# A change to a kernel

A Trainium2 kernel in raw Bass. Each change is traced through the code before it is run; then its result is given, and at the end why.

## The inputs

From the reference program:

~~~python
D_MODEL = 1024
BATCH = 1
SEQ = 256
DEPTH = 2
N_MIXERS = 2
SB_HEADS = 16
SB_HEAD_DIM = D_MODEL // SB_HEADS
SB_BLOCK = 128
RET_HEADS = 4
RET_QK_DIM = D_MODEL // RET_HEADS
RET_V_DIM = 2 * D_MODEL // RET_HEADS
RET_CHUNK = 128
ROPE_BASE = 10000.0
MLP_HIDDEN = 4 * D_MODEL
RMS_EPS = 1e-6
GN_EPS = 1e-6
N_SB_LAYERS = (DEPTH + N_MIXERS - 1) // N_MIXERS
N_RET_LAYERS = DEPTH // N_MIXERS
F32 = jnp.float32
DEPTH_2 = 1
N_META = 16
BLOCK = 128
PAD = BLOCK - N_META
EPS = 1e-6
NEG_INF = -1e30
H_A = 8
DK_A = 128
DV_A = 128
CONV_K = 4
CHUNK = 64
H_B = 8
DH_B = 128
FORGET_BIAS = 2.0
N_KEYS = 128
N_EXPERTS = N_KEYS * N_KEYS
H_P = 8
D_QP = 256
TOPK = 16
PEER_BLOCK = 256
A_QK = H_A * DK_A
A_V = H_A * DV_A
B_W = H_B * DH_B
BRANCH_W = A_V
CONV_CH = 2 * A_QK + A_V
IN_SIZES = (CONV_CH, A_V, H_A, H_A, 3 * B_W, H_B, 2 * D_MODEL)
IN_COLS = 2 * A_QK + 2 * A_V + 2 * H_A + 3 * B_W + H_B + 2 * D_MODEL
_drawn_inputs = setup_inputs
def setup_inputs(seed=0):
    out = dict(first_inputs(seed))
    for name, value in second_inputs(seed + 1).items():
        if name != "x":
            out[name + "_2"] = value
    return out
def setup_inputs(seed=0):
    import zlib
    import numpy as np
    out = dict(_drawn_inputs(seed))
    spreads = {}
    factors = {'norm_mix_2': 4.606,
     'o_norm_a_2': 8.0,
     'q_norm_b_2': 8.0,
     'k_norm_b_2': 8.0,
     'f_bias_2': 4.861,
     'norm_ffn_2': 8.0,
     'peer_wq_2': 4.04,
     'peer_sub_keys_2': 3.98,
     'expert_u_2': 4.446,
     'expert_v_2': 4.003}
    for name, (base, spread) in spreads.items():
        noise = np.random.default_rng([zlib.crc32(name.encode()), seed]).standard_normal(out[name].shape)
        drawn = base * np.exp(spread * noise) if base else spread * noise
        out[name] = jnp.asarray(drawn.astype(out[name].dtype))
    for name, factor in factors.items():
        out[name] = (out[name] * factor).astype(out[name].dtype)
    return out
~~~

## The kernel

This version passes the check below. Parts that the changes do not touch are left out, as marked.

~~~python
from contextlib import ExitStack
import numpy as np
import concourse.bass as bass
from concourse import mybir
F32 = mybir.dt.float32
F32R = mybir.dt.float32r
I32 = mybir.dt.int32
U32 = mybir.dt.uint32
ALU = mybir.AluOpType
ACT = mybir.ActivationFunctionType
AX = mybir.AxisListType.X
P = 128
D = 1024
KD = D // P
S = 256
NT = S // P
META = 16
SM = META + S
# ... lines 19 to 21 left out
H2, DH = 8, 128
# ... lines 23 to 29 left out
SLOTS = 2
PARTS = 2
# ... lines 32 to 43 left out
AT_ONCE = ("ident", "ones", "from_here", "g_mix0", "g_mix1", "g_mlp0", "g_mlp1", "g_mixer", "g_peer_cols")
# ... lines 45 to 59 left out
    at = np.cumsum([0, CONV_CH, D, H2, H2, CONV_CH, H2, 2 * D])
# ... lines 61 to 76 left out
    where, at = {}, 0
# ... lines 78 to 81 left out
def shape_constants():
# ... lines 83 to 85 left out
    c["ones"] = np.ones((P, P))
    c["from_here"] = (p >= f)
    before = (p < f)
    c["sb_keep"] = np.concatenate([before, np.ones((P, P)), before], 1)
# ... lines 90 to 128 left out
        self.sem, self.start, self.total = nc.alloc_semaphore(name), {}, 0
# ... lines 130 to 132 left out
    def at(self, stage, k):
        return self.start[stage] + k
class Steps:
    def __init__(self, nc, name):
        self.sem, self.n = nc.alloc_semaphore(name), 0
# ... lines 138 to 143 left out
        self.name, self.first, self.n = name, first, n
COLS = (("mlp_up0", 16), ("ret_qk", 8), ("mlp_up1", 16), ("conv", 12), ("branch_b", 4), ("queries", 8))
STREAM = (("sb_v", 4), ("sb_qk", 8), ("sb_out", 4), ("mlp_up0", 16), ("mlp_down0", 16), ("ret_qk", 8), ("ret_vg", 16),
          ("ret_out", 8), ("mlp_up1", 16), ("mlp_down1", 16), ("conv", 12), ("fa_qkv", 12), ("delta_z", 4),
          ("gates", 8), ("branch_a", 4), ("branch_b", 4), ("mix_out", 4), ("queries", 8))
N_BLOCKS = sum(n for _, n in STREAM)
# ... lines 150 to 157 left out
CONV_FILLS = range(0, 3)
DELTA_POINTS = ([i for i in range(26) if i not in (2, 12, 16, 18, 25)], [0, 1, 3, 4, 5, 6, 7, 8, 11, 14, 17, 20, 21, 22, 23, 24])
FILL_AT = {(g, p): len(CONV_FILLS) + sum(len(x) for x in DELTA_POINTS[:g]) + i for g in range(2) for i, p in enumerate(DELTA_POINTS[g])}
BETWEEN_FILLS = range(40, 48)
BRANCH_FILLS = range(48, 56)
PUT = ("ret_qk",)
# ... lines 164 to 182 left out
class Program:
# ... lines 184 to 196 left out
        for name, (rows, at, n) in self.where[group].items():
            self.C[name] = t[0:rows, at:at + n]
        return t
    def memory(self):
        nc = self.nc
        self.top = self.most = (nc.sbuf_base + 63) // 32 * 32
        self.C = {}
# ... lines 204 to 206 left out
        self.w_hi = [self.place(f"weights_hi{s}", [P, BLK], F32R) for s in range(SLOTS)]
        self.w_lo = [self.place(f"weights_lo{s}", [P, BLK], F32R) for s in range(SLOTS)]
# ... lines 209 to 224 left out
        self.t_now = self.place_constants("now")
# ... lines 226 to 251 left out
        self.ret_qk = self.place("ret_qk", [P, 16, S])
# ... lines 253 to 281 left out
        at = self.top
# ... lines 283 to 298 left out
        at = self.top
        self.fa_sq = self.place("fa_sq", [P, 2, H2, SM])
        after_sq, self.top = self.top, at
        self.branch = [[self.place(f"branch_{n}0", [P, KD, S], F32R) for n in ("hi", "lo")]]
        self.top = max(self.top, after_sq, after_delta)
        at = self.top
        self.branch.append([self.place(f"branch_{n}1", [P, KD, SM], F32R) for n in ("hi", "lo")])
# ... lines 306 to 327 left out
        self.index = self.place("index", [P, UNITS, TOPK], I32)
# ... lines 329 to 342 left out
    def signals(self):
# ... lines 344 to 355 left out
        self.lo_made = nc.alloc_semaphore("block_lo_made")
# ... lines 357 to 360 left out
        self.st, at = {}, 0
# ... lines 362 to 364 left out
        self.freed_v, self.freed_a = s("cols_banks_freed_by_vector"), s("cols_banks_freed_by_scalar")
        self.cols_done_v, self.cols_done_a = s("cols_made_by_vector"), s("cols_made_by_scalar")
        for name, n in COLS:
            if name != "branch_b":
                self.freed_a.plan(name, n // 2 if name in PUT else n)
            if name in PUT or name == "queries":
                self.freed_v.plan(name, n // 2 if name in PUT else n)
            if name in ("mlp_up0", "mlp_up1", "conv", "branch_b"):
# ... lines 373 to 401 left out
        self.turned, self.turned_hi, self.turned_lo = s("pieces_turned"), s("pieces_hi_made"), s("pieces_lo_made")
# ... lines 403 to 406 left out
        (self.sb_log, self.sb_kept, self.sb_capped, self.sb_out_hi) = (
            nc.alloc_semaphore("sb_" + n) for n in ("log_made", "kept", "capped", "out_hi"))
# ... lines 409 to 418 left out
        (self.small_hi_made, self.small_lo_made, self.small_done, self.lam_exp_b, self.lam_exp_a, self.lam_y, self.lam_soft,
         self.lam_cum, self.lam_eg, self.lam_tail, self.lam_ready, self.tok_turned, self.tok_ready) = (
            nc.alloc_semaphore(n) for n in (
# ... lines 422 to 445 left out
        self.branch_lo = nc.alloc_semaphore("branch_lo_made")
# ... lines 447 to 451 left out
        (self.indexed, self.neg_top, self.gate_exp, self.dots, self.gelu, self.coefs, self.diags, self.added, self.final) = (
            nc.alloc_semaphore(n) for n in ("indices", "neg_top", "gate_exp", "dots", "gelu", "coefs", "diagonals", "rows_added",
# ... lines 454 to 456 left out
    def bank(self, b, width=BANK):
        return self.psum[:, b * BANK:b * BANK + width]
    def banks(self, first, n, width=BANK):
        return self.psum[:, first * BANK:(first + n) * BANK].rearrange("p (b n) -> p b n", b=n)[:, :, 0:width]
    def sync_blocks(self):
        w, own = self.ins["weights"], N_BLOCKS - AHEAD
        for b in range(own):
# ... lines 464 to 467 left out
            if b >= SLOTS:
                self.sp.wait_ge(self.lo_made, PARTS * (b - SLOTS + 1))
# ... lines 470 to 480 left out
    def scalar_split(self, b):
        if b >= N_BLOCKS:
            return
        n = BLK // PARTS
# ... lines 485 to 488 left out
        for p in range(PARTS):
            f = slice(p * n, (p + 1) * n)
            self.act.activation(self.w_hi[b % SLOTS][:, f], raw[:, f], ACT.Copy).then_inc(self.hi_made, 1)
    def vector_split(self, b):
        if b >= N_BLOCKS:
            return
        n = BLK // PARTS
        for p in range(PARTS):
            f = slice(p * n, (p + 1) * n)
            self.dve.wait_ge(self.hi_made, PARTS * b + p + 1)
            self.dve.tensor_tensor(self.w_lo[b % SLOTS][:, f], self.landing(b)[0][:, f], self.w_hi[b % SLOTS][:, f],
                                   ALU.subtract).then_inc(self.lo_made, 1)
    def vector_split_rest(self, b):
        f = slice(BLK // PARTS, BLK)
        self.dve.wait_ge(self.hi_made, PARTS * (b + 1))
        self.dve.tensor_tensor(self.w_lo[b % SLOTS][:, f], self.landing(b)[0][:, f], self.w_hi[b % SLOTS][:, f],
                               ALU.subtract).then_inc(self.lo_made, PARTS)
    def gpsimd_split_first(self, b):
        f = slice(0, BLK // PARTS)
        self.pool.wait_ge(self.hi_made, PARTS * b + 1)
        self.pool.tensor_tensor(self.w_lo[b % SLOTS][:, f], self.landing(b)[0][:, f], self.w_hi[b % SLOTS][:, f],
                                ALU.subtract).then_inc(self.lo_by_pool, 1)
    def product(self, out, w, x, first, last):
        (wh, wl), (xh, xl) = w, x
        self.pe.matmul(out, wh, xh, start=first, stop=False)
        self.pe.matmul(out, wh, xl, start=False, stop=False)
        return self.pe.matmul(out, wl, xh, start=False, stop=last)
    def cols_freed(self, name, s):
# ... lines 517 to 523 stand in the diff
            b = st.first + s
            pe.wait_ge(self.lo_made, PARTS * (b + 1))
            if s >= 4:
# ... lines 527 to 533 stand in the diff
                        pe.wait_ge(self.turned_lo.sem, self.turned_lo.at(turned, k + 1))
                    mm = self.product(out[:, sub, :], [y[:, k, f] for y in w],
                                      (xh[:, k, 0:width], xl[:, k, 0:width]), k == 0, k == KD - 1)
            mm.then_inc(self.blocks_read, 1)
    def cols_bank(self, name, s, width):
        if width > S:
            return self.banks(2 * (s % 4), 2, width)
        return self.bank(COLS_BANKS.get(name, 0) + s % 4).rearrange("p (two n) -> p two n", two=2)
    def rows_bank(self, name, u, t):
        return self.bank(ROWS_BANKS.get(name, 4) + 2 * (u % 2) + t)
    def tensor_rows(self, name, n_k, x, turned=None, ready=None, between=None):
        pe, st, halves = self.pe, self.st[name], HALVES[name]
        per_half = n_k // ROWS_K
        for u in range(halves):
            for kb in range(per_half):
                b = st.first + u * per_half + kb
                last = u == halves - 1 and kb == per_half - 1
                if between and (u, kb) == (1, 2):
                    between()
                if last and turned:
                    pe.wait_ge(self.rows_done.sem, self.rows_done.at(name, NT * u))
                    for k in range(KD // 2):
                        for t in range(NT):
                            tr = self.turn_h(turned, k, t)
                        tr.then_inc(self.turned.sem, 1)
                pe.wait_ge(self.lo_made, PARTS * (b + 1))
                if ready and u == 0:
                    pe.wait_ge(*ready(kb))
                w = [y[b % SLOTS][:, :].rearrange("p (k n) -> p k n", k=ROWS_K) for y in (self.w_hi, self.w_lo)]
                for t in range(NT):
                    if kb == 0 and u >= 2:
                        pe.wait_ge(self.rows_done.sem, self.rows_done.at(name, NT * (u - 2) + t + 1))
                    for k in range(ROWS_K):
                        kk = kb * ROWS_K + k
                        mm = self.product(self.rows_bank(name, u, t), [y[:, kk, t * P:(t + 1) * P] for y in x],
# ... lines 569 to 603 left out
    def scalar_rows(self, name, turned=None, gain=None):
        st = self.st[name]
# ... lines 606 to 611 left out
    def vector_rows(self, name, n_k, evac, turned=None, gain=None):
        st, halves = self.st[name], HALVES[name]
# ... lines 614 to 640 left out
    def scalar_turned(self, name, gain, k0, k1):
        for k in range(k0, k1):
            self.act.wait_ge(self.turned.sem, self.turned.at(name, k + 1))
            self.act.activation(self.x[0][:, k, 0:S], self.turned_bank(name, k), ACT.Copy, scale=gain[:, k:k + 1]).then_inc(self.turned_hi.sem, 1)
    def vector_turned(self, name, gain, k0, k1):
        for k in range(k0, k1):
# ... lines 647 to 655 left out
    def scalar_put(self, name, dst, width):
        st = self.st[name]
        for s in range(st.n):
            self.act.wait_ge(self.blocks_read, st.first + s + 1)
            self.scalar_split(st.first + s + SLOTS)
            if s % 2 == 1:
                self.act.activation(dst[:, 2 * s:2 * s + 2, :], self.cols_bank(name, s, width), ACT.Copy).then_inc(self.freed_a.sem, 1)
    def vector_put(self, name, dst, width):
        st = self.st[name]
        for s in range(st.n):
            self.dve.wait_ge(self.blocks_read, st.first + s + 1)
            self.vector_split(st.first + s + SLOTS)
            if s % 2 == 0:
                self.dve.tensor_copy(dst[:, 2 * s:2 * s + 2, :], self.cols_bank(name, s, width)).then_inc(self.freed_v.sem, 1)
# ... lines 670 to 708 left out
    def tensor_stick(self):
# ... lines 710 to 717 left out
        for t in range(NT):
            mm = pe.matmul(self.bank(0)[:, t * P:(t + 1) * P], self.C["ones"][:, :], self.diag_root[t][:, :], start=True, stop=True)
# ... lines 720 to 741 left out
    def tensor_stick_block(self, i, part):
        pe, sub, key = self.pe, part % 2, part // 2
        b = self.st["sb_qk"].first + 2 * i + key
        if sub == 0:
            pe.wait_ge(self.lo_made, PARTS * (b + 1))
            if i:
                pe.wait_ge(self.sb_put_k if key else self.sb_put_q, i)
        w = [y[b % SLOTS][:, :].rearrange("p (k n) -> p k n", k=KD) for y in (self.w_hi, self.w_lo)]
        f = slice(sub * P, (sub + 1) * P)
        out = self.bank(4 + key)[:, sub * S:(sub + 1) * S]
        for k in range(KD):
            mm = self.product(out, [y[:, k, f] for y in w], [y[:, k, 0:S] for y in self.x], k == 0, k == KD - 1)
        if sub:
            mm.then_inc(self.blocks_read, 1)
    def tensor_stick_out(self, kb, part):
        pe, t, u = self.pe, part % 2, part // 2
        b = self.st["sb_out"].first + 2 * kb + u
        if t == 0:
            pe.wait_ge(self.lo_made, PARTS * (b + 1))
# ... lines 761 to 765 left out
        w = [y[b % SLOTS][:, :].rearrange("p (k n) -> p k n", k=ROWS_K) for y in (self.w_hi, self.w_lo)]
        for k in range(ROWS_K):
# ... lines 768 to 770 left out
            mm = self.product(self.rows_bank("sb_out", u, t), [y[:, kk, t * P:(t + 1) * P] for y in self.sb_o],
# ... lines 772 to 791 left out
    def tensor_stick_sums(self, c):
# ... lines 793 to 796 left out
        for j in range(2):
            L = self.bank(2 * b + j)
            pe.matmul(L[:, 0:S], self.C["from_here"][:, :], self.sb_sp[:, b, j, 0:S], start=True, stop=False)
            pe.matmul(L[:, P:S], self.C["ones"][:, :], self.sb_sp[:, b, j, S:384], start=False, stop=True)
# ... lines 801 to 957 left out
    def scalar_mlp(self, i):
        act, up = self.act, f"mlp_up{i}"
        self.scalar_squares(f"mlp{i}", self.junk_a[:, :])
        st = self.st[up]
        for s in range(st.n):
# ... lines 963 to 966 left out
            act.activation(self.mlp_relu[:, s % 2], self.cols_bank(up, s, S), ACT.Relu).then_inc(self.freed_a.sem, 1)
            act.wait_ge(self.freed_a.sem, self.freed_a.at(up, s + 1))
# ... lines 969 to 973 left out
    def vector_mlp(self, i):
        dve, up = self.dve, f"mlp_up{i}"
        self.vector_squares(f"mlp{i}", self.junk_v[:, :])
        st = self.st[up]
        for s in range(st.n):
            self.vector_split(st.first + s + SLOTS)
            dve.wait_ge(self.freed_a.sem, self.freed_a.at(up, s + 1))
            self.v_step.of(dve.tensor_tensor(self.mlp_sq[:, s % 2], self.mlp_relu[:, s % 2], self.mlp_relu[:, s % 2], ALU.mult))
            dve.wait_ge(self.v_step.sem, self.v_step.n)
            dve.wait_ge(self.cols_done_a.sem, self.cols_done_a.at(up, s + 1))
            dve.tensor_tensor(self.mlp[1][:, 2 * s:2 * s + 2, :], self.mlp_sq[:, s % 2], self.mlp[0][:, 2 * s:2 * s + 2, :],
                              ALU.subtract).then_inc(self.cols_done_v.sem, 1)
        self.vector_inverse(f"mlp{i}")
        dve.wait_ge(self.inverse_ready, i + 1)
        if i == 0:
            self.vector_rows("mlp_down0", HID // P, self.add_scaled_to_h, "ret", self.C["g_mix1"])
        else:
            self.vector_last_rows()
    def head_columns(self, hd):
        return slice(hd * RET_V, (hd + 1) * RET_V)
    def tensor_retention(self):
        pe = self.pe
        self.tensor_cols("ret_qk", self.x, S, "ret", 0, 2)
        self.tensor_diag_ready("ret")
        for t in range(NT):
            mm = pe.matmul(self.bank(4)[:, t * P:(t + 1) * P], self.C["ones"][:, :], self.diag_root[t][:, :], start=True, stop=True)
# ... lines 1000 to 1009 stand in the diff
            self.tensor_retention_rows(hd, 1)
            self.tensor_retention_values(hd)
        pe.wait_ge(self.ret_v_put, RET_H * NT)
        pe.wait_ge(self.ret_g_put, RET_H * NT)
        for kb in range(RET_H):
            for u in range(2):
                if kb == 1 and u == 0:
                    self.tensor_retention_turn(RET_H - 1)
                for t in range(NT):
                    self.tensor_retention_out(kb, u, t)
        self.tensor_turn_rest("ret_out", "mlp1")
    def tensor_retention_rows(self, hd, gate):
        pe, put = self.pe, self.ret_g_put if gate else self.ret_v_put
        for kb in range(2):
            b = self.st["ret_vg"].first + 4 * hd + 2 * gate + kb
            pe.wait_ge(self.lo_made, PARTS * (b + 1))
            w = [y[b % SLOTS][:, :].rearrange("p (k n) -> p k n", k=ROWS_K) for y in (self.w_hi, self.w_lo)]
            for t in range(NT):
                if kb == 0 and hd:
                    pe.wait_ge(put, NT * (hd - 1) + t + 1)
                for k in range(ROWS_K):
                    kk = kb * ROWS_K + k
                    mm = self.product(self.bank(4 + 2 * gate + t), [y[:, kk, t * P:(t + 1) * P] for y in self.x], [y[:, k, :] for y in w],
                                      kk == 0, kk == KD - 1)
            mm.then_inc(self.blocks_read, 1)
    def tensor_retention_scores(self, hd):
        pe, qk, b = self.pe, self.ret_qk, self.bank(hd % 2)
# ... lines 1037 to 1064 left out
    def tensor_retention_out(self, kb, u, t):
        pe = self.pe
        b = self.st["ret_out"].first + 2 * kb + u
        if t == 0:
            pe.wait_ge(self.lo_made, PARTS * (b + 1))
            pe.wait_ge(self.turned_lo.sem, self.turned_lo.at("ret_out", 2 * (kb + 1)))
        w = [y[b % SLOTS][:, :].rearrange("p (k n) -> p k n", k=ROWS_K) for y in (self.w_hi, self.w_lo)]
        for k in range(ROWS_K):
            kk = kb * ROWS_K + k
            mm = self.product(self.rows_bank("ret_out", u, t), [y[:, kk, t * P:(t + 1) * P] for y in self.ret_o], [y[:, k, :] for y in w],
# ... lines 1075 to 1081 left out
    def scalar_retention(self):
# ... lines 1083 to 1085 left out
        self.scalar_put("ret_qk", self.ret_qk, S)
        for hd in range(RET_H):
# ... lines 1088 to 1109 left out
    def vector_rotate(self, key, pair):
        dve, step, o = self.dve, self.v_step, 8 * key + 4 * pair
        for b in range(2):
            dve.wait_ge(*self.cols_freed("ret_qk", o // 2 + b))
        both = self.ret_qk[:, o:o + 4, :].rearrange("p (h two) n -> p h two n", two=2)
# ... lines 1115 to 1127 left out
    def vector_retention(self):
        dve, st, vg, out = self.dve, self.st["ret_qk"], self.st["ret_vg"].first, self.st["ret_out"].first
        self.vector_squares("ret", self.junk_v[:, :])
        self.vector_diag("ret", self.rstd)
        for s in range(st.n):
            dve.wait_ge(self.blocks_read, st.first + s + 1)
            self.vector_split(st.first + s + SLOTS)
            if s % 2 == 0:
                dve.tensor_copy(self.ret_qk[:, 2 * s:2 * s + 2, :], self.cols_bank("ret_qk", s, S)).then_inc(self.freed_v.sem, 1)
# ... lines 1137 to 1143 left out
        for hd in range(RET_H):
# ... lines 1145 to 1215 left out
        dve, st = self.dve, self.st["mlp_down1"]
# ... lines 1217 to 1250 left out
        act, st = self.act, self.st["mlp_down1"]
# ... lines 1252 to 1267 left out
        act.activation(self.small[0][:, :, :], self.C["small"].rearrange("p (k n) -> p k n", k=KD), ACT.Copy).then_inc(self.small_hi_made, 1)
        self.scalar_split(st.first + st.n - 1 + SLOTS)
    def gpsimd_between(self):
        pool = self.pool
        for name, roots, sums, made in (("mixer", self.mixer_root, self.mixer_sum, self.mixer_sums), ("final", self.rstd, self.final_sum, self.final_sums)):
            pool.wait_ge(made, 1)
            pool.tensor_tensor(roots[:, 0:NT], sums[:, 0:NT], self.power[:, :].to_broadcast([P, NT]), ALU.pow).then_inc(self.rooted.sem, NT)
    def mixer_piece(self, k):
        return self.bank(4 + k // 2)[:, k % 2 * S:(k % 2 + 1) * S]
    def piece_scaled(self, k):
        return self.junk_v[:, k % 4 * S:(k % 4 + 1) * S]
    def meta_scaled(self):
        return self.junk_v[:, 0:KD * META].rearrange("p (k n) -> p k n", k=KD)
    def tensor_mixer_pieces(self, pieces):
        for k in pieces:
            for t in range(NT):
                tr = self.pe.transpose(self.mixer_piece(k)[:, t * P:(t + 1) * P], self.hg[:, t, k * P:(k + 1) * P], self.C["ident"][:, :])
        tr.then_inc(self.turned.sem, 1)
    def tensor_mixer_first(self):
        pe = self.pe
        pe.wait_ge(self.meta_normed, 1)
        pe.wait_ge(self.gained, 2)
        for k in range(KD):
            tr = pe.transpose(self.bank(0)[:, k * META:(k + 1) * META], self.meta_rows[:, k * P:(k + 1) * P], self.C["ident"][0:META, 0:META])
        tr.then_inc(self.turned.sem, 1)
# ... lines 1293 to 1304 stand in the diff
        for k in range(KD):
            self.act.wait_ge(self.pieces_scaled, k + 2)
            self.act.activation(self.x[0][:, k, META:SM], self.piece_scaled(k), ACT.Copy).then_inc(self.turned_hi.sem, 1)
    def vector_mixer_norm(self):
        dve = self.dve
        dve.wait_ge(self.turned_hi.sem, self.turned_hi.at("mixer", 1))
        dve.tensor_tensor(self.x[1][:, :, 0:META], self.meta_scaled(), self.x[0][:, :, 0:META], ALU.subtract).then_inc(self.turned_lo.sem, 1)
        dve.wait_ge(self.small_hi_made, 1)
        dve.tensor_tensor(self.small[1][:, :, :], self.C["small"].rearrange("p (k n) -> p k n", k=KD), self.small[0][:, :, :],
                          ALU.subtract).then_inc(self.small_lo_made, 1)
        dve.wait_ge(self.turned_lo.sem, self.turned_lo.at("mixer", 1))
        dve.wait_ge(self.roots_moved.sem, self.roots_moved.at("mixer", 1))
        for k in range(KD + 1):
            if k < KD:
                if k >= 4:
                    dve.wait_ge(self.turned_lo.sem, self.turned_lo.at("mixer", k - 2))
                dve.scalar_tensor_tensor(self.piece_scaled(k), self.mixer_piece(k), self.C["g_mixer"][:, k:k + 1], self.junk_a[:, 0:S],
                                         ALU.mult, ALU.mult).then_inc(self.pieces_scaled, 1)
            if k:
                dve.wait_ge(self.turned_hi.sem, self.turned_hi.at("mixer", k + 1))
                dve.tensor_tensor(self.x[1][:, k - 1, META:SM], self.piece_scaled(k - 1), self.x[0][:, k - 1, META:SM],
                                  ALU.subtract).then_inc(self.turned_lo.sem, 1)
        self.vector_split(self.st["mlp_down1"].first + self.st["mlp_down1"].n - 1 + SLOTS)
        for t in range(NT):
            dve.wait_ge(self.rooted.sem, self.rooted.at("final", t + 1))
            dve.tensor_scalar(self.h[:, t, :], self.hg[:, t, :], self.rstd[:, t:t + 1], None, ALU.mult).then_inc(self.h_normed, 1)
    def row(self, name):
        return self.lam[0:H2, self.LAM.index(name), :]
# ... lines 1333 to 1337 left out
    def tensor_pick(self, out, name, h, quarter, width, start=True):
        at = slice(quarter * QUARTER, quarter * QUARTER + H2)
        return self.pe.matmul(out, self.C["pick"][at, h * P:(h + 1) * P], self.lam[at, self.LAM.index(name), 0:width], start=start, stop=True)
    def small_rows(self, g):
        return self.bank(6, SM)[32 * g:32 * g + H2, :]
    def tensor_small(self):
        pe = self.pe
        pe.wait_ge(self.small_lo_made, 1)
        for k in range(KD):
            mm = self.product(self.bank(6, SM)[0:SMALL_W, :], [y[:, k, :] for y in self.small], [y[:, k, :] for y in self.x],
# ... lines 1348 to 1367 left out
    def vector_lam(self, i):
        dve, C, row, step = self.dve, self.C, self.row, self.v_step
# ... lines 1370 to 1379 left out
        elif i == 1:
# ... lines 1381 to 1384 left out
            ones = C["ones"][0:H2, :]
            for j, (c, n) in enumerate(TILES):
                scan = dve.tensor_tensor_scan(row("G")[:, c:c + n], ones[:, 0:n], row("g")[:, c:c + n], 0.0, ALU.mult, ALU.add)
# ... lines 1388 to 1424 left out
    def tensor_sums(self, squares, c, width):
        for j in range(2):
            mm = self.pe.matmul(self.bank(2 * (c % 3) + j, width), self.C["ones"][:, :], squares[:, j, :], start=True, stop=True)
        mm.then_inc(self.rms_sums.sem, 1)
    def scalar_roots(self, stage, squares, c, width, scale):
        act = self.act
        act.wait_ge(self.rms_sums.sem, self.rms_sums.at(stage, c + 1))
        act.activation(squares, self.banks(2 * (c % 3), 2, width), ACT.Ln, bias=self.C["eps"][:, 0:1], scale=scale).then_inc(self.rms_read.sem, 1)
        act.wait_ge(self.rms_read.sem, self.rms_read.at(stage, c + 1))
        act.activation(squares, squares, ACT.Exp, scale=-0.5).then_inc(self.rms_ready.sem, 1)
    def tensor_conv(self):
        pe, st = self.pe, self.st["conv"]
        xh, xl = self.x
        for s in range(st.n):
            b = st.first + s
            pe.wait_ge(self.lo_made, PARTS * (b + 1))
            if s >= 3:
                pe.wait_ge(self.freed_a.sem, self.freed_a.at("conv", s - 2))
            w = [y[b % SLOTS][:, :].rearrange("p (k n) -> p k n", k=KD) for y in (self.w_hi, self.w_lo)]
            for k, sub in [(k, sub) for k in range(KD) for sub in range(2)] if s == 0 else [(k, sub) for sub in range(2) for k in range(KD)]:
                f = slice(sub * P, (sub + 1) * P)
                if s == 0 and sub == 0:
                    pe.wait_ge(self.turned_lo.sem, self.turned_lo.at("mixer", k + 2))
                mm = self.product(self.conv_bank(s)[:, sub, :], [y[:, k, f] for y in w], (xh[:, k, :], xl[:, k, :]), k == 0, k == KD - 1)
            mm.then_inc(self.blocks_read, 1)
            if s == 0:
                self.tensor_small()
            elif s == 5:
                self.tensor_token_columns()
        for c in range(8):
            pe.wait_ge(self.rms_sq.sem, self.rms_sq.at("conv", c + 1))
            if c < 3:
                pe.wait_ge(self.freed_a.sem, self.freed_a.at("conv", st.n - 2 + c))
# ... lines 1458 to 1465 stand in the diff
        w = self.C["conv"].rearrange("p (c k) -> p c k", k=CONV_K)
        behind = {4: (0, 1), 5: (2, 3), 6: (4, 5), 7: (6,), 8: (7,), 9: (8,), 10: (9,), 11: (10,)}
        act.wait_ge(self.conv_moved, 1)
        for s in range(st.n):
            act.wait_ge(self.blocks_read, st.first + s + 1)
            self.scalar_split(st.first + s + SLOTS)
            at = 2 * (s % 4)
            if s >= 4:
                act.wait_ge(self.cols_done_v.sem, self.cols_done_v.at("conv", s - 3))
            act.activation(self.conv_in[:, at:at + 2, pad:], self.conv_bank(s), ACT.Copy)
            for sub in range(2):
                j = 2 * s + sub
                moved = act.activation(self.conv_out[:, j, :], self.conv_bank(s)[:, sub, :], ACT.Copy, scale=w[:, j, pad:pad + 1])
            moved.then_inc(self.freed_a.sem, 1)
            if s < 4:
                self.scalar_lam(s)
            elif s == 5:
                self.scalar_spread()
            for old in behind.get(s, ()):
                self.scalar_conv_silu(old)
        act.preload_act_table_set(LN_EXP)
        for c in range(8):
# ... lines 1488 to 1495 stand in the diff
        act.activation(x, x, ACT.Silu).then_inc(self.conv_silu, 1)
        if s < 8:
            act.wait_ge(self.conv_silu, s + 1)
            act.activation(self.conv_squares(s), x, ACT.Square).then_inc(self.rms_sq.sem, 1)
    def vector_conv(self):
        dve, pad, st, step = self.dve, CONV_K - 1, self.st["conv"], self.v_step
        w = self.C["conv"].rearrange("p (c k) -> p c k", k=CONV_K)
        for s in range(st.n):
            self.vector_split(st.first + s + SLOTS)
            dve.wait_ge(self.freed_a.sem, self.freed_a.at("conv", s + 1))
            value = {}
            for tap in range(pad):
                for sub in range(2):
                    j = 2 * s + sub
                    x, out, wt = self.conv_in[:, 2 * (s % 4) + sub, tap:tap + SM], self.conv_out[:, j, :], w[:, j, tap:tap + 1]
                    if tap:
                        dve.wait_ge(step.sem, value[sub])
                    ins = dve.scalar_tensor_tensor(out, x, wt, out, ALU.mult, ALU.add)
                    if tap == pad - 1 and sub:
                        ins.then_inc(self.cols_done_v.sem, 1)
                    else:
                        step.of(ins)
                    value[sub] = step.n
            dve.wait_ge(step.sem, step.n)
# ... lines 1520 to 1527 left out
        for i in CONV_FILLS:
# ... lines 1529 to 1532 left out
    def each(self, constant, n, at=0):
# ... lines 1534 to 1546 left out
    def level_count(self, lvl, t):
        return sum(len(self.active(l)) for l in range(1, lvl)) + self.active(lvl).index(t) + 1
    def fill(self, i):
        name, s, sub = HALF_BLOCKS[i]
        return name, s, sub, self.st[name].first + s
    def fill_made(self, i):
        name, s, sub, b = self.fill(i)
        return (self.blocks_read, b + 1) if sub else (self.half_made, i // 2 + 1)
    def tensor_fill(self, i):
        pe = self.pe
        name, s, sub, b = self.fill(i)
        x, width = ([y[:, :, META:SM] for y in self.x], S)
        if name == "fa_qkv":
            x, width = self.x, SM
        elif name == "branch_a":
            x = self.branch[0]
        if sub == 0:
            pe.wait_ge(self.lo_made, PARTS * (b + 1))
        if i:
            pe.wait_ge(self.fill_moved, i)
        w = [y[b % SLOTS][:, :].rearrange("p (k n) -> p k n", k=KD) for y in (self.w_hi, self.w_lo)]
        f = slice(sub * P, (sub + 1) * P)
        for k in range(KD):
            mm = self.product(self.bank(FILL_BANK, width), [y[:, k, f] for y in w], [y[:, k, 0:width] for y in x], k == 0, k == KD - 1)
        mm.then_inc(self.blocks_read if sub else self.half_made, 1)
    def scalar_fill(self, i):
        act = self.act
        name, s, sub, b = self.fill(i)
        c = 2 * s + sub
        act.wait_ge(*self.fill_made(i))
        if name == "fa_qkv":
            act.activation(self.fa_qkv[:, c, :], self.bank(FILL_BANK, SM), ACT.Copy).then_inc(self.fill_moved, 1)
        elif name == "delta_z":
            act.activation(self.spent(0)[:, c // HG, c % HG, :], self.bank(FILL_BANK, S), ACT.Silu).then_inc(self.fill_moved, 1)
        else:
            act.activation(self.y[c // KD][:, c % KD, :], self.bank(FILL_BANK, S), ACT.Copy if c // KD else ACT.Sigmoid).then_inc(self.fill_moved, 1)
        if sub:
            self.scalar_split(b + SLOTS)
    def vector_fill(self, i):
        name, s, sub, b = self.fill(i)
# ... lines 1587 to 1596 left out
        pe, C, d = self.pe, self.C, self.d
# ... lines 1598 to 1756 left out
    def vector_delta(self, group):
# ... lines 1758 to 1783 left out
        for t, (c, n) in enumerate(TILES):
# ... lines 1785 to 1789 left out
            first = dve.tensor_tensor(at, kk[:, 0:HG * n].rearrange("p (h n) -> p h n", h=HG), self.d_gam[0:n, :, tile], ALU.mult)
# ... lines 1791 to 1868 left out
        i, hd = c // 4, 2 * (c % 4)
# ... lines 1870 to 1873 left out
        pe, C = self.pe, self.C
# ... lines 1875 to 1894 left out
    def scalar_outs(self):
# ... lines 1896 to 1902 left out
        for c in range(12):
            squares, width = self.out_squares(c)
            self.scalar_roots("outs", squares, c, width, 1.0 / DH)
# ... lines 1906 to 1910 left out
    def scalar_branch_hi(self, c):
        heads = slice(2 * c, 2 * c + 2)
        self.act.wait_ge(self.rms_scaled.sem, self.rms_scaled.at("outs", 8 + c + 1))
        self.act.activation(self.branch[0][0][:, heads, :], self.delta_outputs()[:, heads, :], ACT.Copy).then_inc(self.branch_hi, 1)
    def vector_branch_lo(self, c):
        heads = slice(2 * c, 2 * c + 2)
        self.dve.wait_ge(self.branch_hi, c + 1)
        self.dve.tensor_tensor(self.branch[0][1][:, heads, :], self.delta_outputs()[:, heads, :], self.branch[0][0][:, heads, :],
                               ALU.subtract).then_inc(self.branch_lo, 1)
    def vector_outs(self):
        dve, C, ws = self.dve, self.C, self.stat[:, 0:1]
# ... lines 1922 to 1940 left out
            if c == 3:
                both = out.rearrange("p (a h) n -> p a h n", a=2)
                dve.wait_ge(self.rms_sq.sem, self.rms_sq.at("outs", 2))
                dve.tensor_tensor(both, both, z, ALU.mult).then_inc(self.z_gated, 1)
                dve.wait_ge(self.z_gated, 1)
            if c > 9:
                self.vector_branch_lo(c - 10)
            if c in (3, 6, 10):
                self.vector_fill(self.OUT_FILLS[{3: 3, 6: 7, 10: 10}[c]])
        for c in range(2, 4):
            self.vector_branch_lo(c)
    def tensor_forgetting(self):
        pe, C = self.pe, self.C
        q, k = self.fa_qkv[:, 0:H2, :], self.fa_qkv[:, H2:2 * H2, :]
        for i in range(H2 + 2):
            if i < H2:
                if i == 0:
                    pe.wait_ge(self.rms_read.sem, self.rms_read.at("outs", 12))
                    pe.wait_ge(self.rms_scaled.sem, self.rms_scaled.at("outs", 8))
                if i >= 2:
                    pe.wait_ge(*self.attended("shifted", "fa", i - 1))
                for t in range(NT):
                    w = META + P * (t + 1)
                    pe.matmul(self.fa_scores(i, t), q[:, i, META + t * P:META + (t + 1) * P], k[:, i, 0:w], start=True, stop=False)
# ... lines 1965 to 1970 stand in the diff
                if h:
                    pe.wait_ge(*self.attended("outputs", "fa", h))
                for t in range(NT):
                    for j in range(t + 2):
                        n = TILES[j][1]
                        mm = pe.matmul(self.fa_values(t, 1), self.fa_v[0:n, j, h * P:(h + 1) * P], self.fa_p[0:n, 2 * t + j, :],
                                       start=(j == 0), stop=(j == t + 1))
                mm.then_inc(self.attention["values"].sem, 1)
            if i < H2:
                if i == 0:
                    pe.wait_ge(self.branch_lo, 4)
                self.tensor_fill(BRANCH_FILLS[i])
            h = i - 1
            if 0 <= h < H2:
                pe.wait_ge(*self.attended("differences", "fa", h + 1))
                if h:
                    pe.wait_ge(*self.attended("weights", "fa", h))
                for t in range(NT):
                    for j in range(t + 2):
# ... lines 1990 to 1995 stand in the diff
        return self.bank(6)[:, t * P:(t + tiles) * P]
    def scalar_forgetting(self):
        act, fs = self.act, self.fa_stat
        for i in range(H2 + 3):
            if i < H2:
                act.wait_ge(*self.attended("bounded", "fa", i + 1))
                for t in range(NT):
                    x = self.fa_x[:, i % 2, t, 0:META + P * (t + 1)]
                    e = act.activation(x, x, ACT.Exp, bias=fs[:, i, 0, t:t + 1], accum_out=fs[:, i, 1, t:t + 1])
                e.then_inc(self.attention["exp"].sem, 1)
            h = i - 3
            if h >= 0:
                act.wait_ge(*self.attended("outputs", "fa", h + 1))
                act.activation(self.branch[1][0][:, h, 0:S], self.spent(1)[:, h // HG, h % HG, :], ACT.Copy).then_inc(self.branch_hi, 1)
            h = i - 1
            if 0 <= h < H2:
                act.wait_ge(*self.attended("sums", "fa", h + 1))
                if h:
                    act.wait_ge(*self.attended("values", "fa", h))
                for t in range(NT):
                    ps = self.bank(4 + t)
                    act.activation(self.fa_p[0:META, 2 * t, :], ps[0:META, 0:P], ACT.Copy)
                    p = act.activation(self.fa_p[:, 2 * t + 1:3 * t + 2, :], ps[:, P:(t + 2) * P].rearrange("p (a b) -> p a b", b=P), ACT.Copy)
                p.then_inc(self.attention["weights"].sem, 1)
            if i < H2 and i % 2:
                self.scalar_split(self.st["branch_a"].first + i // 2 + SLOTS)
    def vector_forgetting(self):
        dve, C, step, fs = self.dve, self.C, self.v_step, self.fa_stat
        for i in range(H2 + 3):
# ... lines 2025 to 2040 left out
                dve.wait_ge(step.sem, step.n)
                for t in range(NT):
                    if t:
                        dve.wait_ge(*self.attended("shifted", "fa", i + 1))
                    m = dve.tensor_reduce(fs[:, i, 0, t:t + 1], self.fa_x[:, i % 2, t, 0:META + P * (t + 1)], AX, ALU.max, negate=True)
                m.then_inc(self.attention["bounded"].sem, 1)
            h = i - 2
            if 0 <= h < H2:
                dve.wait_ge(*self.attended("values", "fa", h + 1))
                dve.tensor_copy(self.spent(1)[:, h // HG, h % HG, :], self.fa_values(0, NT)).then_inc(self.attention["outputs"].sem, 1)
            if i < H2:
                if i % 2:
                    self.vector_fill(BRANCH_FILLS[i - 1])
                dve.wait_ge(*self.attended("exp", "fa", i + 1))
                step.of(dve.reciprocal(fs[:, i, 2, :], fs[:, i, 1, :]))
                dve.wait_ge(step.sem, step.n)
                for t in range(NT):
                    x = self.fa_x[:, i % 2, t, 0:META + P * (t + 1)]
                    r = dve.tensor_scalar(x, x, fs[:, i, 2, t:t + 1], None, ALU.mult)
                r.then_inc(self.attention["differences"].sem, 1)
            h = i - 3
            if h >= 0:
                dve.wait_ge(self.branch_hi, 4 + h + 1)
                dve.tensor_tensor(self.branch[1][1][:, h, 0:S], self.spent(1)[:, h // HG, h % HG, :], self.branch[1][0][:, h, 0:S],
# ... lines 2065 to 2072 stand in the diff
        act, st = self.act, self.st["branch_b"]
        act.activation(self.y[1][:, :, :], self.y[1][:, :, :], ACT.Sigmoid).then_inc(self.gates_b, 1)
        for s in range(st.n):
            self.scalar_split(st.first + s + SLOTS)
            act.wait_ge(self.merged, s + 1)
            if s == 0:
                act.dma_start(self.t_peer[:, :], self.ins["constants_peer"]).then_inc(self.peer_landed, 16)
            act.activation(self.branch[0][0][:, 2 * s:2 * s + 2, :], self.y[0][:, 2 * s:2 * s + 2, :], ACT.Copy).then_inc(self.merged_hi, 1)
        self.scalar_rows("mix_out", "peer", self.C["g_peer_cols"])
    def vector_merge(self):
        dve, y, step, st = self.dve, self.y, self.v_step, self.st["branch_b"]
        self.vector_split(st.first - 1 + SLOTS)
        dve.wait_ge(self.fill_moved, len(HALF_BLOCKS))
        dve.wait_ge(self.gates_b, 1)
        for s in range(st.n):
            at = slice(2 * s, 2 * s + 2)
            dve.wait_ge(self.blocks_read, st.first + s + 1)
            dve.tensor_tensor(y[1][:, at, :], self.cols_bank("branch_b", s, S), y[1][:, at, :], ALU.mult).then_inc(self.y_gated, 1)
            dve.wait_ge(self.y_gated, s + 1)
            dve.tensor_tensor(y[0][:, at, :], y[0][:, at, :], y[1][:, at, :], ALU.add).then_inc(self.merged, 1)
            self.vector_split(st.first + s + SLOTS)
            dve.wait_ge(self.merged_hi, s + 1)
            dve.tensor_tensor(self.branch[0][1][:, at, :], y[0][:, at, :], self.branch[0][0][:, at, :],
                              ALU.subtract).then_inc(self.cols_done_v.sem, 1)
        dve.wait_ge(self.h_normed, 2)
        self.vector_rows("mix_out", KD, self.add_to_h, "peer", self.C["g_peer_cols"])
    def tensor_experts(self):
        pe, st, keys = self.pe, self.st["queries"], self.C["keys"]
        def scores(s):
# ... lines 2102 to 2104 left out
            pe.wait_ge(self.freed_v.sem, self.freed_v.at("queries", s + 1))
            pe.wait_ge(self.freed_a.sem, self.freed_a.at("queries", s + 1))
# ... lines 2107 to 2115 left out
        for s in range(st.n):
            b = st.first + s
            pe.wait_ge(self.lo_made, PARTS * (b + 1))
            if s in (2, 3):
                pe.wait_ge(self.lo_by_pool, s - 1)
            if s >= 2:
                pe.wait_ge(self.freed_v.sem, self.freed_v.at("queries", s - 1))
                pe.wait_ge(self.freed_a.sem, self.freed_a.at("queries", s - 1))
            w = [y[b % SLOTS][:, :].rearrange("p (k n) -> p k n", k=KD) for y in (self.w_hi, self.w_lo)]
            for sub in range(2):
                f = slice(sub * P, (sub + 1) * P)
                for k in range(KD):
                    if s == 0 and sub == 0:
                        pe.wait_ge(self.turned_lo.sem, self.turned_lo.at("peer", k + 1))
                    mm = self.product(self.bank(4 + 2 * (s % 2) + sub, S), [y[:, k, f] for y in w],
# ... lines 2131 to 2161 left out
    def scalar_experts(self):
        act, st = self.act, self.st["queries"]
# ... lines 2164 to 2170 left out
        for s in range(st.n):
            act.wait_ge(self.blocks_read, st.first + s + 1)
            act.activation(self.queries[:, s % 2, 1, :], self.query_bank(s, 1), ACT.Copy).then_inc(self.freed_a.sem, 1)
# ... lines 2174 to 2184 left out
        for u in range(UNITS):
            for g, (k0, k1) in enumerate(GROUPS[u]):
                if (u, g) != (0, 0):
                    self.scalar_group(u, g, k0, k1)
# ... lines 2189 to 2194 left out
    def scalar_group(self, u, g, k0, k1):
        act = self.act
        act.wait_ge(self.dots, u * TOPK + k1)
        act.activation(self.coef[:, u, k0:k1], self.act_in[:, u, k0:k1], ACT.Gelu).then_inc(self.gelu, 1)
        act.wait_ge(self.coefs, sum(len(x) for x in GROUPS[:u]) + g + 1)
        for k in range(k0, k1):
            n = u * TOPK + k
            if n >= TOPK and (k % 4 == 0 or k == k0):
                act.wait_ge(self.added, n - TOPK + min(4 - k % 4, k1 - k))
            act.activation(self.diag[:, k, :], self.C["ident"][:, :], ACT.Copy, scale=self.coef[:, u, k:k + 1]).then_inc(self.diags, 1)
    def vector_experts(self):
        dve, st = self.dve, self.st["queries"]
        self.vector_squares("peer", self.tokens[:, 0, :])
        for s in range(st.n):
# ... lines 2209 to 2211 left out
            dve.tensor_copy(self.queries[:, s % 2, 0, :], self.query_bank(s, 0)).then_inc(self.freed_v.sem, 1)
            if s == 0:
                self.vector_choose(0, "halves")
            elif s == 1:
                self.vector_choose(0, "index")
# ... lines 2217 to 2227 left out
            elif s == 6:
                self.vector_choose(1, "pairs")
                self.vector_choose(1, "index")
# ... lines 2231 to 2237 left out
        for u in range(UNITS):
            for g, (k0, k1) in enumerate(GROUPS[u]):
                if u or g > 1:
                    self.vector_dots(u, k0, k1)
                if u or g:
                    self.vector_coefs(u, g, k0, k1)
# ... lines 2244 to 2257 left out
    CHOICE = ("halves", "pairs", "index")
    def vector_choose(self, u, part):
# ... lines 2260 to 2287 left out
        dve.scalar_tensor_tensor(self.index[:, u, :], self.half_index[:, 0, :], float(KEYS), self.half_index[:, 1, :], ALU.mult,
# ... lines 2289 to 2297 left out
    def vector_dots(self, u, k0, k1):
        dve, t = self.dve, u % NT
        for k in range(k0, k1):
# ... lines 2301 to 2305 left out
    def vector_coefs(self, u, g, k0, k1):
# ... lines 2307 to 2312 left out
        dve.scalar_tensor_tensor(self.coef[:, u, k0:k1], self.coef[:, u, k0:k1], self.soft[:, u, 2:3], self.gate[:, u, k0:k1],
                                 ALU.mult, ALU.mult).then_inc(self.coefs, 1)
    def gpsimd_experts(self):
# ... lines 2316 to 2320 left out
        for u in range(UNITS):
            pool.wait_ge(self.indexed, u + 1)
            for k in range(TOPK):
                n = u * TOPK + k
                if EARLY - AHEAD <= n < EARLY + SLOTS:
                    pool.wait_ge(self.lo_made, PARTS * (N_BLOCKS - AHEAD - SLOTS + n - (EARLY - AHEAD) + 1))
# ... lines 2327 to 2330 left out
                pool.indirect_dma_start(self.uv[ROW_BUFFER[n]][:, :], None, self.ins["expert_uv"],
                                        bass.IndirectOffsetOnAxis(ap=self.index[:, u, k:k + 1], axis=0)).then_inc(self.uv_in[ROW_BUFFER[n]], 16)
# ... lines 2333 to 2359 left out
    def scalar_program(self):
        act = self.act
        act.dma_start(self.t_now[:, :], self.ins["constants_now"]).then_inc(self.now_landed, 16)
# ... lines 2363 to 2445 left out
~~~

## The check

Each version is built for the chip and then run in the instruction-level simulator with its race detector on. The run must end, and the outputs must be finite and agree with the reference within bounds. A version can fail by a data race, a semaphore race, a deadlock, NaN or inf, wrong values, a read of memory that it has not written, or a refusal by the build. The simulator fills memory that was never written with NaN and refuses most reads of bytes that still belong to an earlier tile.

## Change 1, to the kernel above

~~~diff
--- before.py
+++ after.py
@@ -517,7 +517,7 @@
         if name in PUT and s % 2 == 0:
             return self.freed_v.sem, self.freed_v.at(name, s // 2 + 1)
         return self.freed_a.sem, self.freed_a.at(name, s // 2 + 1 if name in PUT else s + 1)
-    def tensor_cols(self, name, x, width, turned=None, s0=0, s1=None):
+    def tensor_cols(self, name, x, width, turned=None, s0=0, s1=None, started=False):
         pe, st = self.pe, self.st[name]
         xh, xl = x
         for s in range(s0, s1 or st.n):
@@ -527,7 +527,7 @@
                 pe.wait_ge(*self.cols_freed(name, s - 4))
             w = [y[b % SLOTS][:, :].rearrange("p (k n) -> p k n", k=KD) for y in (self.w_hi, self.w_lo)]
             out = self.cols_bank(name, s, width)
-            for sub in range(2):
+            for sub in range(int(started and s == 0), 2):
                 f = slice(sub * P, (sub + 1) * P)
                 for k in range(KD):
                     if turned and s == 0 and sub == 0:
@@ -1000,10 +1000,11 @@
         mm.then_inc(self.roots_spread.sem, 1)
         self.tensor_cols("ret_qk", self.x, S, None, 2, 8)
         pe.wait_ge(self.turns_scaled, 2)
-        pe.wait_ge(self.freed_v.sem, self.freed_v.at("ret_qk", 4))
-        pe.wait_ge(self.freed_a.sem, self.freed_a.at("ret_qk", 4))
         for hd in range(RET_H):
             self.tensor_retention_rows(hd, 0)
+            if hd == 0:
+                pe.wait_ge(self.freed_v.sem, self.freed_v.at("ret_qk", 4))
+                pe.wait_ge(self.freed_a.sem, self.freed_a.at("ret_qk", 4))
             self.tensor_retention_scores(hd)
             if hd:
                 self.tensor_retention_turn(hd - 1)
@@ -1293,12 +1294,18 @@
         self.tensor_mixer_pieces(range(KD // 2))
     def tensor_mixer_norm(self):
         pe = self.pe
+        self.tensor_idle(1, 2)
         pe.wait_ge(self.gained, 4)
         self.tensor_mixer_pieces(range(KD // 2, KD))
+        self.tensor_idle(3, 2)
         pe.wait_ge(self.diag_v.sem, self.diag_v.at("mixer", NT))
         for t in range(NT):
             mm = pe.matmul(self.bank(2)[:, t * P:(t + 1) * P], self.C["ones"][:, :], self.diag_root[t][:, :], start=True, stop=True)
         mm.then_inc(self.turned.sem, 1)
+        self.tensor_idle(3, 3)
+    def tensor_idle(self, bank, n):
+        for _ in range(n):
+            self.pe.matmul(self.bank(bank, 3 * P), self.C["ones"][:, :], self.t_now[:, 0:3 * P], start=True, stop=True)
     def scalar_mixer_norm(self):
         self.act.wait_ge(self.turned.sem, self.turned.at("mixer", 4))
         self.act.activation(self.junk_a[:, 0:S], self.bank(2, S), ACT.Copy).then_inc(self.roots_moved.sem, 1)
@@ -1458,8 +1465,8 @@
             else:
                 pe.wait_ge(self.rms_read.sem, self.rms_read.at("conv", c - 2))
             self.tensor_sums(self.conv_squares(c), c, SM)
-            if c in (2, 5, 7):
-                self.tensor_fill(CONV_FILLS[c // 3])
+            if c in (1, 5, 7):
+                self.tensor_fill(CONV_FILLS[(1, 5, 7).index(c)])
         pe.wait_ge(self.rms_read.sem, self.rms_read.at("conv", 8))
     def scalar_conv(self):
         act, pad, st = self.act, CONV_K - 1, self.st["conv"]
@@ -1488,8 +1495,8 @@
             self.scalar_roots("conv", self.conv_squares(c), c, SM, 1.0)
             if c in (2, 5):
                 self.scalar_fill(CONV_FILLS[c // 3])
+        self.scalar_fill(CONV_FILLS[2])
         self.scalar_conv_silu(st.n - 1)
-        self.scalar_fill(CONV_FILLS[2])
     def scalar_conv_silu(self, s):
         act, x = self.act, self.conv_out[:, 2 * s:2 * s + 2, :]
         act.wait_ge(self.cols_done_v.sem, self.cols_done_v.at("conv", s + 1))
@@ -1965,6 +1972,8 @@
                 for t in range(NT):
                     mm = self.tensor_pick(self.fa_scores(i, t), "ncum", i, t, META + P * (t + 1), start=False)
                 mm.then_inc(self.attention["scores"].sem, 1)
+            if i >= H2:
+                self.tensor_branch_start(3 * (i - H2), 3 * (i - H2) + 3)
             h = i - 2
             if h >= 0:
                 pe.wait_ge(*self.attended("weights", "fa", h + 1))
@@ -1990,6 +1999,15 @@
                         c, n = TILES[j]
                         tr = pe.transpose(self.bank(4 + t)[0:n, j * P:(j + 1) * P], self.fa_x[:, h % 2, t, c:c + n], C["ident"][:, :])
                 tr.then_inc(self.attention["sums"].sem, 1)
+    def tensor_branch_start(self, k0, k1):
+        pe, b = self.pe, self.st["branch_b"].first
+        w = [y[b % SLOTS][:, :].rearrange("p (k n) -> p k n", k=KD) for y in (self.w_hi, self.w_lo)]
+        if k0 == 0:
+            pe.wait_ge(self.lo_made, PARTS * (b + 1))
+        for k in range(k0, k1):
+            pe.wait_ge(self.branch_lo, 4 + k + 1)
+            self.product(self.cols_bank("branch_b", 0, S)[:, 0, :], [y[:, k, 0:P] for y in w], [y[:, k, 0:S] for y in self.branch[1]],
+                         k == 0, k == KD - 1)
     def fa_scores(self, h, t):
         return self.bank(2 * (h % 2) + t, META + P * (t + 1))
     def fa_values(self, t, tiles):
@@ -2065,8 +2083,8 @@
                                   ALU.subtract).then_inc(self.branch_lo, 1)
     def tensor_merge(self):
         pe = self.pe
-        pe.wait_ge(self.branch_lo, 4 + H2)
-        self.tensor_cols("branch_b", self.branch[1], S)
+        self.tensor_branch_start(6, KD)
+        self.tensor_cols("branch_b", self.branch[1], S, started=True)
         self.tensor_rows("mix_out", KD, self.branch[0], "peer",
                          lambda kb: (self.cols_done_v.sem, self.cols_done_v.at("branch_b", 2 * kb + 2)))
     def scalar_merge(self):
~~~

### Trace

1. The hunks, in order.
 - `tensor_cols` gains `started`; with it, s=0 runs only sub=1.
 - `tensor_retention`: the waits on `freed_v` and `freed_a` at ("ret_qk", 4) move behind `tensor_retention_rows(0, 0)`, which writes banks 4 and 5.
 - `tensor_mixer_norm`: seven dummy fp32 matmuls through `tensor_idle`, two into bank 1 and five into bank 3, 384 columns each.
 - `tensor_conv`: fill 0 goes after c=1 instead of c=2.
 - `scalar_conv`: `scalar_fill(2)` goes before `scalar_conv_silu(11)`.
 - `tensor_forgetting`: `tensor_branch_start` for k 0..2 at i=8 and k 3..5 at i=9, in `cols_bank("branch_b", 0, S)`.
 - `tensor_merge`: k 6..7, then `tensor_cols(..., started=True)` instead of one wait for `branch_lo` 12.

2. `range(int(started and s == 0), 2)`: other callers have `started=False`, giving `range(0, 2)`. For branch_b, s=0 gives sub 1 only, s=1..3 give both. `mm.then_inc(self.blocks_read, 1)` still fires once per block, so block counts hold.

3. Retention. Does `tensor_retention_rows(0, 0)` overwrite ret_qk columns not yet copied out? It writes `self.bank(4 + 2 * gate + t)`: banks 4 and 5. The ret_qk columns use base + s%4, the base table being left out. The root matmul writes bank 4 right after columns s=0,1, with no printed wait for their copies. A base of 4 would lose column s=0 there, which fits only base 0, so the columns sit in banks 0..3. Bank 4 also held the spread roots; `pe.wait_ge(self.turns_scaled, 2)` remains ahead of the rows. Its incrementing lines are left out, but the wait is unchanged and no freed wait speaks of bank 4 under base 0. Turned pieces are covered by the "ret" waits in `tensor_cols`.

4. Can these rows hang without the copies? Blocks 0 and 1 of ret_vg need `lo_made`. Vector makes them with `vector_split(st.first + s + SLOTS)` at s=6 and s=7, after `blocks_read`, which PE has already supplied. No increment needed comes from PE work behind the rows. `tensor_retention_scores(0)` writes `bank(hd % 2)`, bank 0, and both moved waits stand before it. Later heads run behind them too. Closed.

5. `tensor_idle` operands: stationary `C["ones"]` [128,128] and moving `t_now[:, 0:384]`, written into 1536 bytes of a 2048-byte bank. Is `t_now` that wide, and written? `AT_ONCE` starts with ident, ones, from_here, each 128 columns and 128 rows: 384. The assignment of that tuple to group "now" is left out, but the names agree, and `act.dma_start(self.t_now[:, :], ...)` fills the whole tile. PE already uses constants of this kind long before. Ones matmuls with fp32 `diag_root` are the same operand type. Values are finite.

6. Does any engine still read bank 1 at the first idle? Last users can be mlp_up1 columns or mlp_down1 rows. The mlp_up1 columns are drained through relu before mlp_down1 can consume its inputs. For the rows, `tensor_mixer_first` waits `gained` 2 and then transposes k 0..3 over both t, so 2 stands for the first half of columns; if the rows base were 0, that half would be banks 0 and 1, already drained. With base 4, bank 1 is not theirs. The meta transposes use bank 0, a different bank.

7. Bank 3: both idle calls stand after `gained` 4, when both halves are drained. Scalar reads bank 2 for `roots_moved` and vector reads banks 4..7; neither is bank 3. The idle with 3 matmuls follows the `turned` increment, so scalar's bank 2 read runs beside a bank 3 write, allowed. Conv then overwrites with `start=True` on the same engine; the Trainium skill's PSUM page states matmuls start and complete in program order. Nothing reads the dummy results.

8. Conv fill 0 after c=1. PE by then has `rms_sq` 2 and `freed_a` at conv 11. `tensor_fill(0)` has no `fill_moved` wait and needs `lo_made` for fa_qkv block 0: vector splits it at the top of s=10, scalar at s=10. Both precede anything PE owes after c=1. The bank: forgetting uses 0..6 beside fills, so FILL_BANK fits only 7, outside sums' banks 0..5 and bank 6. Could an earlier reader of bank 7 be exposed? The `lo_made` wait places vector past s=9, and `freed_a` 11 places scalar past s=10; the old wait added only scalar's s=11, which reads conv banks. The token-column lines are left out, but they belong to s=5.

9. Scalar side. `scalar_fill(0)` runs after roots c=2, waiting `rms_sums` 3; PE gets to c=2 after fill 0, waiting `rms_sq` 3 and `freed_a` 12, both made earlier. Fill 1 after c=5 waits `fill_moved` 1, given after scalar c=2. Fill 2 after c=7 waits `fill_moved` 2, given after scalar c=5. The index tuple yields 0, 1, 2.

10. `scalar_fill(2)` before `scalar_conv_silu(11)`: it waits `half_made` 2, from PE at c=7. Does PE at c=7 need silu(11)? It waits `rms_sq` 8, whose squares come only from s<8, and `rms_read` 6. No cycle. Its target `fa_qkv[:, 2, :]` follows fills 0 and 1, which already landed before silu(11). `conv_silu` still reaches 12.

11. Branch start, weights. `lo_made` for branch_b block 0: scalar splits first+i//2+2 of branch_a, so i=5 gives that block. Vector's `vector_merge` starts at branch_b block 1, so block 0 was split before, by the fill at i=7 at latest. PE at i=8 meets it. The slot stays until `blocks_read`, incremented only in `tensor_cols`.

12. Branch start, data and deadlock. i=8, k=0..2 waits `branch_lo` 5, 6, 7: heads 0..2, vector at i=3..5. i=9, k=3..5 waits up to 10: head 5, vector i=8. Vector at i=8 waits values 7, which PE issues at i=8 after its branch start; scalar at i=8 needs outputs 6, from vector i=7. All precede PE's i=9. The merge's k=6,7 wait 11 and 12, equal to the removed 4+H2. Scalar's hi copy precedes each lo, so both halves are ordered. `branch_lo` has vector as sole incrementer.

13. Bank of that partial sum. mix_out rows take default banks 4..7 while later branch_b columns are unread, so branch_b fits base 0: bank 0. Head 6 used it for scores; PE waited differences 7 at i=7, behind vector's reads of those scores. Head 7 is in banks 2 and 3. Does anything clear the open group? At i=8 and 9 PE writes banks 4, 5 and 6 only; scores and fills need i<8. The PSUM page limits a `start` clearing to its own bank. Sub 1's start in bank 0 follows k=7 of sub 0, already complete. Sum order is k=0..7, start at 0, stop at 7.

14. Weighing: the riskiest access is the partial sum kept open in bank 0 across i=8, 9; differences 7 before it and the absence of other bank 0 writes close it. Next is bank 1 of the idles, closed by `gained` 2. No fault was met; the left-out bank tables remain the uncertainty. The forecast is a pass.

Verdict before the run: it passes the check (chance of passing: 88 in 100).

### Result

The version passed the check. It also gave the right result on a Trainium2 chip.

## Why change 1 passed

A near version deadlocked:

~~~text
DeadlockException: Deadlock detected!
simulate(): machine quiescent with 53 timeline(s) still parked — deadlock:
  core 0 I-10506: parked on SemWait { wait: SyncWait { sync_type: semaphore, id: 116, ant_name: Some("blocks_read"), wait_mode: sem_ge_imm, wait_value: Some(125), wait_reg: None }, receive_overhead_ns: 8 }
  core 0 I-12963: parked on SemWait { wait: SyncWait { sync_type: semaphore, id: 188, ant_name: Some("rms_roots"), wait_mode: sem_ge_imm, wait_value: Some(7), wait_reg: None }, receive_overhead_ns: 7 }
[cut]
~~~

From that version to this one:

~~~diff
--- before.py
+++ after.py
@@ -1467,5 +1467,5 @@
             self.tensor_sums(self.conv_squares(c), c, SM)
             if c in (1, 5, 7):
-                self.tensor_fill(CONV_FILLS[(c + 1) // 3])
+                self.tensor_fill(CONV_FILLS[(1, 5, 7).index(c)])
         pe.wait_ge(self.rms_read.sem, self.rms_read.at("conv", 8))
     def scalar_conv(self):
~~~

The riskiest place is the pairing of fills across queues. `scalar_conv` runs `scalar_fill(CONV_FILLS[c // 3])` at c=2 and 5, then `CONV_FILLS[2]`, so it expects fills 0, 1, 2. On PE, `CONV_FILLS[(1, 5, 7).index(c)]` issues exactly 0, 1, 2, each after its sums. The rule comes from the code: every wait needs the increments that bring its semaphore to its value, and only fill 1 (sub 1) increments `blocks_read` for that block.

The near version's `(c + 1) // 3` gives 0, 2, 2 for c = 1, 5, 7, so fill 1 is never issued. `STREAM` before `fa_qkv` totals 124 blocks, hence `fill_made(1)` is `blocks_read` 125, the value printed for I-10506. That is likely `scalar_fill(1)` after c=5. PE at c=5 would run fill 2, which waits `fill_moved` 2 while only 1 has been given. I-12963 on `rms_roots` 7 is likely a consumer of the roots of c=6, which scalar never reaches; the message names no engine.

The other new access that could break, the sum left open in bank 0, is closed by the wait for `differences` 7 at i=7 and by the absence of scores or fills once i reaches 8.

The trace in hindsight. The forecast was right. Step 9 decided it: the tuple yields 0, 1, 2, matched to scalar's fills. Step 10 is false in "`rms_read` 6": the wait is `at("conv", c - 2)`, which at c=7 is 5; its conclusion stands, since scalar gives that inside its loop before fill 2. Steps 3, 6, 8 and 13 inferred banks from left-out tables, step 5 the contents of `t_now`, and step 11 the vector split inside `vector_fill`. The result settles that this version runs and gives right values, in the simulator and on a chip; it does not show those individual layouts.

To carry over. When a fill is moved to another loop trip, evaluate its index expression for every trip and match the list with the order the consuming engine waits for, including which fill carries the block's `blocks_read` increment.
